# A change to a kernel

A Trainium2 kernel in raw Bass. Each change is traced through the code before it is run; then its result is given, and at the end why.

## The inputs

From the reference program:

~~~python
D_MODEL = 1024
BATCH = 1
SEQ = 512
DEPTH = 2
GRID_W = 64
CTX_LEN = 256
EPS = 1e-6
F32 = jnp.float32
A_HEADS = 4
A_HEAD_DIM = 64
A_WIDTH = A_HEADS * A_HEAD_DIM
A_CHUNK = 128
B_HEADS = 8
B_NOPE = 64
B_ROPE = 32
B_QK = B_NOPE + B_ROPE
B_V = 64
B_WIDTH = B_HEADS * B_V
B_Q_RANK = 256
B_KV_RANK = 128
B_QBLOCK = 128
ROPE_THETA = 10000.0
C_HEADS = 4
C_DK = 64
C_DV = 64
C_KWIDTH = C_HEADS * C_DK
C_WIDTH = C_HEADS * C_DV
C_CHUNK = 64
D_MIX = A_WIDTH + B_WIDTH + C_WIDTH
IN_SPLITS = (A_WIDTH, A_WIDTH, B_Q_RANK, B_KV_RANK, B_ROPE, C_KWIDTH, C_KWIDTH, C_KWIDTH, C_WIDTH, C_WIDTH)
D_IN = sum(IN_SPLITS)
SPLIT_IDX = tuple(sum(IN_SPLITS[:i + 1]) for i in range(len(IN_SPLITS) - 1))
P_HEADS = 8
P_KEY_DIM = 256
P_N_KEYS = 128
P_N_EXPERTS = P_N_KEYS * P_N_KEYS
P_TOPK = 16
P_TOKEN_BLOCK = 128
kernel_name = 'hybrid_dit_gmlp_mla_hgrn2_peer'
_drawn_inputs = setup_inputs
def setup_inputs(seed: int = 0) -> dict:
    key = jax.random.key(seed)
    ks = jax.random.split(key, 26)
    def nrm(k, shape, scale=1.0):
        return jax.random.normal(k, shape, dtype=F32) * scale
    def gain(k, shape):
        return 1.0 + 0.02 * jax.random.normal(k, shape, dtype=F32)
    return {
        'x': nrm(ks[0], (BATCH, SEQ, D_MODEL)),
        'c': nrm(ks[1], (BATCH, D_MODEL)),
        'ctx': nrm(ks[2], (BATCH, CTX_LEN, D_MODEL)),
        'c_ctx': nrm(ks[3], (D_MODEL,)),
        'ln1_w': gain(ks[4], (DEPTH, D_MODEL)),
        'ln2_w': gain(ks[5], (DEPTH, D_MODEL)),
        'w_mod': nrm(ks[6], (DEPTH, D_MODEL, 6 * D_MODEL), 0.5 * D_MODEL ** -0.5),
        'b_mod': nrm(ks[7], (DEPTH, 6 * D_MODEL), 0.02),
        'w_in': nrm(ks[8], (DEPTH, D_MODEL, D_IN), D_MODEL ** -0.5),
        'w_out': nrm(ks[9], (DEPTH, D_MIX, D_MODEL), D_MIX ** -0.5),
        'a_norm_w': gain(ks[10], (DEPTH, A_WIDTH)),
        'a_w_s': nrm(ks[11], (DEPTH, A_HEADS, A_CHUNK, A_CHUNK), A_CHUNK ** -0.5),
        'a_b_s': gain(ks[12], (DEPTH, A_HEADS, A_CHUNK)),
        'b_q_norm_w': gain(ks[13], (DEPTH, B_Q_RANK)),
        'b_w_uq': nrm(ks[14], (DEPTH, B_Q_RANK, B_HEADS * B_QK), B_Q_RANK ** -0.5),
        'b_kv_norm_w': gain(ks[15], (DEPTH, B_KV_RANK)),
        'b_w_ukv': nrm(ks[16], (DEPTH, B_KV_RANK, B_HEADS * (B_NOPE + B_V)), B_KV_RANK ** -0.5),
        'b_q_head_norm_w': gain(ks[17], (DEPTH, B_QK)),
        'b_k_head_norm_w': gain(ks[18], (DEPTH, B_QK)),
        'c_lb_logits': nrm(ks[19], (DEPTH, 2, C_KWIDTH)),
        'c_out_norm_w': gain(ks[20], (DEPTH, C_DV)),
        'p_w_q': nrm(ks[21], (DEPTH, D_MODEL, P_HEADS * P_KEY_DIM), D_MODEL ** -0.5),
        'p_sub_keys': nrm(ks[22], (DEPTH, P_HEADS, 2, P_N_KEYS, P_KEY_DIM // 2), (P_KEY_DIM // 2) ** -0.5),
        'p_u': nrm(ks[23], (DEPTH, P_N_EXPERTS, D_MODEL), D_MODEL ** -0.5),
        'p_v': nrm(ks[24], (DEPTH, P_N_EXPERTS, D_MODEL), 1.0),
    }
def setup_inputs(seed=0):
    import zlib
    import numpy as np
    out = dict(_drawn_inputs(seed))
    spreads = {}
    factors = {'a_norm_w': 2.968,
     'a_b_s': 3.076,
     'b_q_norm_w': 7.634,
     'b_kv_norm_w': 4.848,
     'b_q_head_norm_w': 7.867,
     'b_k_head_norm_w': 6.51,
     'c_out_norm_w': 3.658}
    for name, (base, spread) in spreads.items():
        noise = np.random.default_rng([zlib.crc32(name.encode()), seed]).standard_normal(out[name].shape)
        drawn = base * np.exp(spread * noise) if base else spread * noise
        out[name] = __import__('jax').numpy.asarray(drawn.astype(out[name].dtype))
    for name, factor in factors.items():
        out[name] = (out[name] * factor).astype(out[name].dtype)
    return out
~~~

## The kernel

This version passes the check below. Parts that the changes do not touch are left out, as marked.

~~~python
from collections import defaultdict
from contextlib import ExitStack
import numpy as np
import concourse.bass as bass
from concourse import mybir
P = 128
DEPTH = 2
D = 1024
KD = D // P
NCTX, NLAT = 256, 512
T = NCTX + NLAT
NTT = T // P
# ... lines 13 to 19 left out
AX = mybir.AxisListType
LAT, CTX = (NCTX, NLAT, 0), (0, NCTX, 1)
BH, BN, BR, BV = 8, 64, 32, 64
BQK = BN + BR
# ... lines 24 to 29 stand in the diff
MOD_FIRST = 2 * KD
MOD_LATER = DEPTH * MOD_TILES - MOD_FIRST
MOD_OWN, MOD_NEXT = (32, 16), (24, 8)
OWN0 = (MOD_FIRST, MOD_FIRST + MOD_OWN[0] + MOD_NEXT[0])
NEXT0 = tuple(n + m for n, m in zip(OWN0, MOD_OWN))
assert NEXT0[-1] + MOD_NEXT[-1] == DEPTH * MOD_TILES
# ... lines 36 to 41 left out
N_TILES = DEPTH * LAYER_TILES
# ... lines 43 to 58 left out
GATHERED = (((0, P), (P, P), (NCTX, HALF)), ((NCTX, P), (NCTX + P, HALF)))
# ... lines 60 to 82 left out
    def upto(self, sem, k=1):
        self.n[sem] += k
        return self.at(sem, self.n[sem])
# ... lines 86 to 95 left out
def build_program(nc, mod_pairs, mod_tiles, tiles, x_in, consts, params, bmod, cond, cond_rows, arow, aws, bw, keys, lblog, rope, expert_pairs, rows0, rows1, gates, out):
    sem_ctx = ExitStack()
    def semaphore(name):
        return sem_ctx.enter_context(nc.semaphore(name))
# ... lines 100 to 122 left out
    psum_V_full = semaphore("psum_V_full")
    psum_V_free = semaphore("psum_V_free")
# ... lines 125 to 130 left out
    dve_chain = semaphore("dve_chain")
# ... lines 132 to 153 left out
    khat_ready = semaphore("khat_ready")
    gx_exp = semaphore("gx_exp")
    khT_ready = semaphore("khT_ready")
    states_zero = semaphore("states_zero")
# ... lines 158 to 166 stand in the diff
    o_root = semaphore("o_root")
    units_done = semaphore("units_done")
    o_normed = semaphore("o_normed")
    bw_landed = semaphore("bw_landed")
# ... lines 171 to 207 left out
    def place(name, shape, dt=F32, offset=None):
        size = int(np.prod(shape[1:])) * 4
        if offset is None:
            offset = at[0]
            at[0] += (size + 31) // 32 * 32
        return nc.alloc_sbuf_tensor_at(name, shape, dt, offset=offset)
    xT = place("xT", [P, KD, T])
    raw = place("raw", [P, RAW, D])
    SH = at[0]
    split_hi = place("split_hi", [P, SPLIT, KD, P], F32R)
    split_lo = place("split_lo", [P, SPLIT, KD, P], F32R)
    HB = at[0]
    h_hi = place("h_hi", [P, KD, T], F32R)
    h_lo = place("h_lo", [P, KD, T], F32R)
    CW = consts.shape[1]
    cst = place("cst", [P, CW])
    mod = place("mod", [P, DEPTH * MOD_TILES, 2])
    modA = place("modA", [P, DEPTH, 2, KD, 2])
    par = place("par", [P, DEPTH, NPAR])
    bm = place("bm", [P, DEPTH * MOD_TILES])
    lb = place("lb", [P, 8, 4])
    c_raw = place("c_raw", [P, KD, 2])
    small = place("small", [P, 160])
    first_key = place("first_key", [P, 4, 2])
    ident2 = place("ident2", [P, HALF])
    RB = at[0]
    assert RB + 75520 <= nc.sbuf_usable_end, (RB + 75520, nc.sbuf_usable_end)
    def in_r(name, offset, shape, dt=F32):
        assert offset + int(np.prod(shape[1:])) * 4 <= nc.sbuf_usable_end - RB, name
        return place(name, shape, dt, RB + offset)
    o = [0]
    def const(w):
        o[0] += w
# ... lines 241 to 247 stand in the diff
    a_bias = in_r("a_bias", 73472, [P, 2, P])
    a_norm = in_r("a_norm", 74496, [P, 256])
    mod_w = [place("mod_w%d" % m, [P, 2, KD, P], F32, SH + 8192 * m) if m < 2 else
             in_r("mod_w%d" % m, 15360 + 8192 * (m - 2), [P, 2, KD, P]) for m in range(MOD_SLOTS)]
# ... lines 252 to 258 left out
    ci = in_r("ci", 27648, [P, NTT, 256])
    cq = in_r("cq", 33792, [P, 2, T])
    lf = in_r("lf", 39936, [P, 4, T])
    kk = in_r("kk", 52224, [P, 4, T])
    cb_f = in_r("cb_f", 0, [P, 2, T])
# ... lines 264 to 275 stand in the diff
    lvls = (place("lvl0", [P, 2, NLB, P], F32, SH), place("lvl1", [P, 2, NLB, P], F32, SH + 8192),
            place("lvl2", [P, 2, NLB, P], F32, HL + 12288))
    def halves(ap, offset, m, step):
        return bass.AP(ap.tensor, ap.offset + offset, [list(ap.ap[0]), [2 * m, P // (2 * m)], [step, 2], [1, m]])
    o_sq = in_r("o_sq", 24576, [P, T])
    o_rt = in_r("o_rt", 70656, [P, T])
    w_uq = place("w_uq", [P, 2048 + 1024], F32, SH + 18432)
    bc = in_r("bc", 27648, [P, 4, T])
    pt = in_r("pt", 39936, [P, PT_SLOTS, 2, NLAT])
    vt = place("vt", [P, NTT, BH // 2, 3 * BV], F32, SH)
    qn = in_r("qn", 52224, [P, 2, T])
    kn = in_r("kn", 58368, [P, 2, T])
    q_sq = place("q_sq", [P, T], F32, HL + 18432)
    k_sq = place("k_sq", [P, T], F32, HL + 21504)
    q_raw = place("q_raw", [P, T], F32, HL)
    q_rot = place("q_rot", [P, T], F32, HL + 3072)
    k_raw = place("k_raw", [P, T], F32, HL + 6144)
    h_rt = place("h_rt", [P, 2, T], F32, HL + 9216)
    sums = in_r("sums", 64512, [P, 2, T])
    cond_r = place("cond_r", [P, 2, D], F32, SH + 18432)
    mod_prod = place("mod_prod", [P, D], F32, SH + 18432 + 8192)
    cond_late = in_r("cond_late", 0, [P, 2, D])
    prod_late = in_r("prod_late", 8192, [P, D])
    mod_sum = place("mod_sum", [P, MOD_OWN[0], 2], F32, SH + 18432 + 12288)
# ... lines 300 to 335 left out
    W_hi, W_lo, gel, g_in, rows = [], [], [], [], []
# ... lines 337 to 344 left out
    psV = nc.alloc_psum_tensor("psV", [P, 4, 512], F32)
    psA = nc.alloc_psum_tensor("psA", [P, 4, 512], F32)
    def resident(q):
        return psV[:, q] if q < 4 else psA[:, q - 3]
    def y_bank(j, c):
        return psV[:, 0] if j == 2 else psA[:, 2 * j + c]
    IN0 = [l * LAYER_TILES for l in range(DEPTH)]
# ... lines 352 to 358 left out
    def recurrence_units(l):
        return [(hp, s, tt, tt == (s + n) // P - 1) for hp in range(2) for s, n, _ in segs_of(l, False)
                for tt in range(s // P, (s + n) // P)]
# ... lines 362 to 365 left out
        l, t = divmod(n, LAYER_TILES)
        assert t < PLAIN_TILES
        return l * PLAIN_TILES + t
    block = sem_ctx.enter_context(nc.Block())
# ... lines 370 to 375 stand in the diff
        tile_n = [0]
        passed = [0]
        fresh = [None]
        def mm(out_, lhsT, rhs, start, stop, last=False):
            ins = nc.tensor.matmul(out_, lhsT, rhs, start=start, stop=stop)
            if passed[0] and not last:
                ins.then_inc(tile_passed, passed[0])
                passed[0] = 0
            return ins
# ... lines 385 to 390 left out
        def three(out_, a_hi, a_lo, b_hi, b_lo, start, stop):
            mm(out_, a_hi, b_hi, start, False)
            mm(out_, a_hi, b_lo, False, False)
            return mm(out_, a_lo, b_hi, False, stop, last=stop)
        def feature_tile(ring, segs, banks=2):
            w = next_tile()
            ps, full, free = (psA, psum_A_full, psum_A_free) if ring == "A" else (psV, psum_V_full, psum_V_free)
# ... lines 398 to 422 left out
        def sum_rows(segs, matrix, src, steps=1, rows=P):
            f = seen.bank(psum_A_free)
            pe.wait_ge(psum_A_free, seen.upto(psum_A_free, 2))
            for b, (s, n, _) in enumerate(segs):
                for k in range(steps):
                    ins = mm(psA[0:rows, f + b, 0:n], matrix, src(k)[:, s:s + n], k == 0, k == steps - 1,
                             last=k == steps - 1)
            ins.then_inc(psum_A_full, 2)
        def modulation():
            f = seen.bank(psum_V_free)
            pe.wait_ge(psum_V_free, seen.upto(psum_V_free, 4))
# ... lines 434 to 439 left out
            ins.then_inc(psum_V_full, 4)
# ... lines 441 to 469 left out
                    feature_tile("V", own)
                    held[l].append(seen.n[psum_V_free])
                elif p not in (5, 9):
                    feature_tile("A", both if p < 4 or p in (10, 13) else own)
# ... lines 474 to 476 left out
        def gated_mlp(l):
# ... lines 478 to 480 left out
            for hp in range(2):
                f = seen.bank(psum_V_free)
                pe.wait_ge(psum_V_free, seen.upto(psum_V_free, 2))
# ... lines 484 to 490 left out
                ins.then_inc(psum_V_full, 2)
        def hgrn(l):
# ... lines 493 to 504 left out
            for i in range(NTT - 1):
                f = seen.bank(psum_V_free)
                pe.wait_ge(psum_V_free, seen.upto(psum_V_free, 2))
                for d in range(2):
                    c = (chunk_f, chunk_b)[d][i]
                    for t in range(2):
                        dt = 2 * d + t
                        ins = mm(psV[:, f, dt * P:(dt + 1) * P], khT[:, c, dt], ci[:, c, t * P:(t + 1) * P],
                                 True, True, last=dt == 3)
                ins.then_inc(psum_V_full, 2)
            pe.wait_ge(qexp_ready, seen.upto(qexp_ready))
            pe.wait_ge(state_ready, seen.upto(state_ready))
            def scores(u):
                hp, _, tt, _ = units[u]
                lvl = lvls[u % 3]
# ... lines 520 to 536 stand in the diff
                t = tt - s // P
                own_tokens = slice(tt * P, (tt + 1) * P)
                o_ = psA[:, fo, t * P:(t + 1) * P]
                ins = mm(o_, states[:, hp, tt], lf[:, hp, own_tokens], True, False, last=True)
# ... lines 541 to 555 stand in the diff
                    out_full[l].append(seen.n[psum_A_free])
                    pe.sem_inc(att_used, 1)
                else:
                    ins.then_inc(att_used, 1)
            units = recurrence_units(l)
            scores(0)
            pe.wait_ge(psum_V_full, seen.n[psum_V_free])
            pe.sem_inc(unit_passed, 1)
            for u, (_, s, tt, _) in enumerate(units):
                if u + 1 < len(units):
                    scores(u + 1)
                if tt == s // P:
                    fo = seen.bank(psum_A_free)
                    out_bank[l].append(fo)
                    pe.wait_ge(psum_A_free, seen.upto(psum_A_free, 2))
                output(u, fo)
        def attention(l):
# ... lines 573 to 576 left out
            def project_q(h):
                f = seen.bank(psum_A_free)
                pe.wait_ge(psum_A_free, seen.upto(psum_A_free, 2))
                for b, (s, n, _) in enumerate(own):
# ... lines 581 to 613 left out
            def turned_scores(h, s, n, j):
                f = seen.bank(psum_A_free)
                pe.wait_ge(psum_A_free, seen.upto(psum_A_free, 2))
                for b in range(2):
                    c = (2 * j + b) * P
                    ins = mm(psA[:, f + b, 0:n], kn[0:BQK + 1, h % 2, c:c + P], qn[0:BQK + 1, h % 2, s:s + n], True, True,
                             last=True)
# ... lines 621 to 633 left out
            pe.wait_ge(psum_V_free, seen.n[psum_V_free] + 4)
# ... lines 635 to 644 left out
            for h in range(-1, BH):
# ... lines 646 to 684 left out
                last = (0, NCTX, 0) if context else (s1, n1, 2)
# ... lines 686 to 697 left out
                feature_tile("V", segs)
# ... lines 699 to 702 left out
        def route(l):
            segs = segs_of(l, False)
            pe.wait_ge(keys_landed, seen.upto(keys_landed, 16))
            def score(t):
                pe.wait_ge(q_ready, seen.upto(q_ready))
                f = seen.bank(psum_V_free)
                pe.wait_ge(psum_V_free, seen.upto(psum_V_free, 2))
# ... lines 710 to 713 left out
                ins.then_inc(psum_V_full, 2)
            for t in range(WQ_TILES):
                feature_tile("A", segs)
# ... lines 717 to 729 left out
            pe.wait_ge(psum_V_free, seen.upto(psum_V_free, 2))
# ... lines 731 to 748 left out
            pe.sem_inc(psum_V_full, 2)
            for n in range(EX0[l], EX0[l] + EXPERT_TILES, 2):
                seen.n[raw_landed[n % RAW]] += 16
        def build_gates(l):
            tb0, tb1 = gate_blocks(l)
            assert not passed[0]
            with pe.Fori(0, (tb1 - tb0) // 2) as i:
                seen.enter(i, {oh_ready: 2 * GROUPS, oh_first: 2 * GROUPS, oh_last: GROUPS, psum_A_free: 2 * GROUPS})
                for g in range(2 * GROUPS):
# ... lines 758 to 763 left out
                    for j in range(4):
                        ins = mm(psA[:, f, j * P:(j + 1) * P], onehot[:, g % 4, 1, j], onehot[:, g % 4, 0, j], True, True,
                                 last=True)
# ... lines 767 to 770 left out
        def experts(l):
# ... lines 772 to 782 left out
            def apply_v(w, c, part, first=False, end=False):
                for i in part:
                    k, a, b, q, c0 = pieces[i]
# ... lines 786 to 823 left out
            pe.wait_ge(psum_V_free, seen.n[psum_V_free] + 4)
# ... lines 825 to 838 left out
            for j, (_, count) in enumerate(GATHERED[l]):
                for k in range(KD):
                    y_ = y_token(j)[:, k]
                    c0 = k * count
# ... lines 843 to 852 left out
        pe.sem_inc(psum_V_free, 4)
# ... lines 854 to 865 left out
        pe.wait_ge(psum_V_full, seen.n[psum_V_free])
    @block.sync
    def _(sp):
        seen = Counts()
# ... lines 870 to 939 left out
    def _(pool):
        seen = Counts()
# ... lines 942 to 950 left out
        a_weights(0)
        for b in range(2):
            seen.n[g_stored[b]] = 16
        for l in range(DEPTH):
# ... lines 955 to 960 stand in the diff
                pool.dma_start(cond_late[:], cond_rows).then_inc(cond_landed, 16)
            pool.wait_ge(mix_ready, seen.upto(mix_ready, KD))
            pool.dma_start(keysT[:], keys[l]).then_inc(keys_landed, 16)
            tb0, tb1 = gate_blocks(l)
# ... lines 965 to 968 left out
            def first_one_hots(i, last):
                for g in range(2 * GROUPS):
                    pool.wait_ge(oh_passed, seen.at(oh_passed, base + g - 2 + (2 * GROUPS * steps if last else 0)))
                    pool.wait_ge(pool_chain, seen.upto(pool_chain))
                    if not last:
# ... lines 974 to 1003 left out
            last = len(GATHERED[l]) - 1
# ... lines 1005 to 1020 left out
    def _(act):
        seen = Counts()
        seen.n[psum_A_free] = 4
        A = nc.scalar.activation
        splits = [0]
        def split_to(end):
            while splits[0] < end:
# ... lines 1028 to 1033 left out
                A(split_hi[:, n % SPLIT].rearrange("p k n -> p (k n)"), raw[:, n % RAW, :], ACT.Copy).then_inc(hi_done, 1)
# ... lines 1035 to 1065 left out
        def copy_pair(f, segs, fn, dst, rows=slice(0, P), src_rows=None, **kw):
# ... lines 1067 to 1070 left out
        def token_values(dst, segs):
            for s, n, _ in segs:
                f = seen.bank(psum_A_full)
                act.wait_ge(psum_A_full, seen.upto(psum_A_full, 2))
                A(dst[:, s // P:(s + n) // P, :].rearrange("p t c -> p (t c)"), pair(f)[:, 0:2 * n], ACT.Copy).then_inc(psum_A_free, 2)
                act.wait_ge(psum_A_free, seen.upto(psum_A_free, 2))
        def in_projection(l):
# ... lines 1078 to 1130 left out
            for t in range(2):
                copy_pair(banks[t], own, ACT.Copy, au[:, t]).then_inc(psum_A_free, 2)
                act.wait_ge(psum_A_free, seen.upto(psum_A_free, 2))
            for t in range(2):
                f, full = held[l][2 * t:2 * t + 2]
                act.wait_ge(psum_V_full, full)
                for b, (s, n, _) in enumerate(own):
                    ins = A(cg[:, t, s:s + n], psV[:, f + b, 0:n], ACT.Silu)
                ins.then_inc(psum_V_free, 2)
                act.wait_ge(psum_V_free, full + 4)
# ... lines 1141 to 1161 left out
        def hgrn(l):
            for tt in range(NTT):
                f = seen.bank(psum_A_full)
                act.wait_ge(psum_A_full, seen.upto(psum_A_full, 2))
                A(khT[:, tt].rearrange("p d n -> p (d n)"), psA[:, f, :], ACT.Copy).then_inc(psum_A_free, 2)
                act.wait_ge(psum_A_free, seen.upto(psum_A_free, 2))
            act.sem_inc(khT_ready, 1)
            for d, part in enumerate((cb_f, cb_b)):
                ins = A(lf[:, 2 * d:2 * d + 2], part[:], ACT.Exp)
            ins.then_inc(gx_exp, 1)
            act.wait_ge(gx_exp, seen.upto(gx_exp))
# ... lines 1173 to 1178 stand in the diff
            units = recurrence_units(l)
            decays(0)
            for u, (hp, s, tt, end) in enumerate(units):
                if u + 1 < len(units):
                    decays(u + 1)
                if end:
                    seen.n[psum_A_full] += 2
                    seen.n[psum_A_free] += 2
        def attention(l):
            own, both = segs_of(l, False), segs_of(l, True)
            t0 = own[-1][0]
            act.wait_ge(units_done, seen.upto(units_done))
            A(k_sq[64:96, :], krx[64:96, 0, :], ACT.Square).then_inc(kr_squared, 1)
            act.wait_ge(kr_squared, seen.upto(kr_squared))
            def project_q(h):
# ... lines 1194 to 1197 left out
                for b, (s, n, _) in enumerate(own):
                    A(q_raw[0:BQK, s:s + n], psA[0:BQK, f + b, 0:n], ACT.Copy)
                    A(q_sq[0:BQK, s:s + n], psA[0:BQK, f + b, 0:n], ACT.Square)
                    ins = A(q_rot[64:96, s:s + n], psA[96:128, f + b, 0:n], ACT.Copy)
                ins.then_inc(psum_A_free, 2)
                act.wait_ge(psum_A_free, seen.upto(psum_A_free, 2))
            def project_k(h):
                f = seen.bank(psum_A_full)
                act.wait_ge(psum_A_full, seen.upto(psum_A_full, 2))
                for b, (s, n, _) in enumerate(both):
                    A(k_raw[0:BN, s:s + n], psA[0:BN, f + b, 0:n], ACT.Copy)
# ... lines 1209 to 1212 left out
            def roots(hp=None):
# ... lines 1214 to 1225 left out
                if hp is not None:
                    f = seen.bank(psum_A_full)
                    act.wait_ge(psum_A_full, seen.upto(psum_A_full, 2))
                    if l or hp:
                        act.wait_ge(o_normed, 2 * l + hp)
# ... lines 1231 to 1317 left out
        def mix_high(chunks):
            for k in chunks:
                act.wait_ge(mix_lo, seen.upto(mix_lo))
                A(h_hi[:, k, T0[0]:T], mixF[:, k, T0[0]:T], ACT.Copy).then_inc(mix_ready, 1)
                act.wait_ge(mix_ready, seen.upto(mix_ready))
        def route(l):
            segs = segs_of(l, False)
            for t in range(WQ_TILES):
# ... lines 1326 to 1328 left out
                copy_pair(f, segs, ACT.Copy, q_hp[:, t % 2]).then_inc(psum_A_free, 2)
                act.wait_ge(psum_A_free, seen.upto(psum_A_free, 2))
                act.sem_inc(q_ready, 1)
            for j in range(len(GATHERED[l])):
                f = seen.bank(psum_A_full)
                act.wait_ge(psum_A_full, seen.upto(psum_A_full, 2))
                A(h_token(j), as_h(psA[:, f:f + 2, :].rearrange("p b n -> p (b n)"), j), ACT.Copy).then_inc(psum_A_free, 2)
                act.wait_ge(psum_A_free, seen.upto(psum_A_free, 2))
            act.sem_inc(htok_ready, 1)
            for tt in route_order(l):
# ... lines 1339 to 1345 left out
                A(idxT[:, :, tt * P:(tt + 1) * P],
                                psA[:, f, 0:384].rearrange("p (j t) -> p j t", j=3), ACT.Copy).then_inc(psum_A_free, 1)
# ... lines 1348 to 1352 left out
        def build_gates(l):
# ... lines 1354 to 1362 left out
            def move_gates(i, count):
                for b in range(2):
                    act.wait_ge(g_stored[b], seen.at(g_stored[b], seen.n[g_stored[b]]))
                    seen.n[g_stored[b]] += 16
                    for g in range(b * GROUPS, (b + 1) * GROUPS):
# ... lines 1368 to 1373 left out
                        A(g_buf[:, b, :, 4 * (g - b * GROUPS):4 * (g - b * GROUPS) + 4],
                          psA[:, f, :].rearrange("p (t i) -> p i t", t=4), ACT.Copy).then_inc(psum_A_free, 1)
# ... lines 1376 to 1379 left out
            A(minus_gate[:, start:tb1 * TB], idxT[:, 2, start:tb1 * TB], ACT.Copy, scale=-1.0).then_inc(act_chain, 1)
# ... lines 1381 to 1389 left out
        def experts(l):
# ... lines 1391 to 1396 left out
            def high(c, s):
# ... lines 1398 to 1400 left out
                A(W_hi[l][:, c], gel[l][:, c], ACT.Copy).then_inc(whi_ready, 1)
            unit = [0]
            def weigh(count):
                for _ in range(count):
# ... lines 1405 to 1412 left out
                    A(w, w, ACT.Copy, scale=pick_g[:, u:u + 1]).then_inc(pick_gated, 1)
# ... lines 1414 to 1470 left out
    def _(dve):
        seen = Counts()
        seen.n[psum_V_free] = 4
        V = nc.vector
        splits = [0]
        def split_one():
# ... lines 1477 to 1483 left out
            V.tensor_tensor(split_lo[:, n % SPLIT].rearrange("p k n -> p (k n)"), raw[:, n % RAW, :],
                            split_hi[:, n % SPLIT].rearrange("p k n -> p (k n)").bitcast(F32), ALU.subtract).then_inc(lo_done, 1)
# ... lines 1486 to 1539 left out
        def value_squares(l):
            t0 = segs_of(l, False)[-1][0] // P
            dve.wait_ge(av_squared, seen.upto(av_squared))
            V.tensor_reduce(small[:, 4 * t0:24], av_sq[:, t0:].rearrange("p t (h c) -> p (t h) c", c=64), AX.X, ALU.add).then_inc(a_sums, 1)
            dve.wait_ge(a_sums, seen.upto(a_sums))
        def value_norm(l):
# ... lines 1546 to 1548 left out
            V.tensor_tensor(v4, v4, small[:, 24 + 4 * t0:48].unsqueeze(2).broadcast_to([P, 24 - 4 * t0, 64]), ALU.mult).then_inc(dve_chain, 1)
            dve.wait_ge(dve_chain, seen.upto(dve_chain))
            dve.wait_ge(aw_landed, seen.upto(aw_landed, 48))
            V.tensor_tensor(av[:, t0:], av[:, t0:], a_norm[:].unsqueeze(1).broadcast_to([P, NTT - t0, 256]), ALU.mult).then_inc(vn_ready, 1)
# ... lines 1553 to 1568 left out
        def in_projection(l):
# ... lines 1570 to 1583 left out
            for sem in (psum_V_full, psum_V_free):
                seen.n[sem] += 4
        def gated_mlp(l):
            segs = segs_of(l, False)
            for hp in range(2):
                f = seen.bank(psum_V_full)
                dve.wait_ge(psum_V_full, seen.upto(psum_V_full, 2))
                for b, (s, n, _) in enumerate(segs):
                    ins = V.tensor_tensor(mixF[:, hp, s:s + n].rearrange("p (t c) -> p t c", c=P),
                                          psV[:, f + b, 0:n].rearrange("p (t c) -> p t c", c=P),
                                          a_bias[:, hp].unsqueeze(1).broadcast_to([P, n // P, P]), ALU.add)
                ins.then_inc(psum_V_free, 2)
                dve.wait_ge(psum_V_free, seen.upto(psum_V_free, 2))
            t0 = segs[-1][0]
            V.tensor_tensor(mixF[:, 0:2, t0:T], mixF[:, 0:2, t0:T], au[:, :, t0:T], ALU.mult)
        def hgrn(l):
            own = segs_of(l, False)
            units = recurrence_units(l)
            def log_decays(u):
                hp, _, tt, _ = units[u]
# ... lines 1604 to 1618 stand in the diff
            log_decays(0)
            log_decays(1)
            gated_mlp(l)
            V.tensor_tensor(kk_sum[:], kk[:, 0:2], kk[:, 2:4], ALU.add).then_inc(dve_chain, 1)
            dve.wait_ge(dve_chain, seen.upto(dve_chain))
# ... lines 1624 to 1632 left out
            for d in range(2):
                ins = V.tensor_tensor(lf[:, 2 * d:2 * d + 2, t0:T], lf[:, 2 * d:2 * d + 2, t0:T], cq[:, :, t0:T], ALU.mult)
# ... lines 1635 to 1637 left out
            for i in range(NTT - 1):
                f = seen.bank(psum_V_full)
                dve.wait_ge(psum_V_full, seen.upto(psum_V_full, 2))
                for d in range(2):
                    order = chunk_f if d == 0 else chunk_b
                    c, nxt = order[i], order[i + 1]
                    for t in range(2):
                        dt = 2 * d + t
                        for r in (slice(0, 64), slice(64, 128)):
                            ins = V.scalar_tensor_tensor(
                                states[r, dt, nxt, r], states[r, dt, c, r], small[r, 52 + 6 * dt + c:53 + 6 * dt + c],
                                psV[r, f, dt * P + r.start:dt * P + r.stop], ALU.mult, ALU.add)
                ins.then_inc(psum_V_free, 2)
                dve.wait_ge(psum_V_free, seen.upto(psum_V_free, 2))
            dve.sem_inc(state_ready, 1)
            def decayed(u):
                hp, _, tt, _ = units[u]
                lvl = lvls[u % 3]
                c0 = tt * P
                dve.wait_ge(lvl_exp, seen.upto(lvl_exp))
                for li, m in enumerate(LEVELS):
                    k3 = halves(lvl[:, 0, li], 0, m, m)
                    V.tensor_tensor(k3, k3, halves(kk[:, hp, c0:c0 + P], 0, m, 2 * T + m), ALU.mult)
                V.tensor_tensor(lvl[:, 1], lvl[:, 1], cq[:, hp, c0:c0 + P].unsqueeze(1).broadcast_to([P, NLB, P]),
                                ALU.mult).then_inc(qk_ready, 1)
                dve.wait_ge(qk_ready, seen.upto(qk_ready))
# ... lines 1664 to 1678 stand in the diff
                if not end:
                    return
                f = out_bank[l][groups[0]]
                groups[0] += 1
                n = (tt + 1) * P - s
                dve.wait_ge(psum_A_full, out_full[l][groups[0] - 1])
                o_ = mixF[:, 6 + hp, s:s + n]
                V.tensor_copy(o_, psA[:, f, 0:n]).then_inc(dve_chain, 1)
                dve.wait_ge(dve_chain, seen.upto(dve_chain))
                V.tensor_tensor(o_, o_, psA[:, f + 1, 0:n], ALU.add).then_inc(psum_A_free, 2)
# ... lines 1689 to 1699 left out
            dve.wait_ge(att_used, seen.upto(att_used, 2))
            collect(len(units) - 1)
            dve.wait_ge(unit_passed, seen.upto(unit_passed, 3))
            dve.sem_inc(units_done, 1)
        def attention(l):
# ... lines 1705 to 1721 left out
            V.tensor_tensor(krx[R, 0], krx[R, 0], krx[R, 1], ALU.add).then_inc(dve_chain, 1)
            dve.wait_ge(dve_chain, seen.upto(dve_chain))
            N = slice(0, 64)
            def project(h, part):
# ... lines 1726 to 1732 left out
                else:
# ... lines 1734 to 1736 left out
                    V.tensor_tensor(q_raw[R, t0:T], q_raw[R, t0:T], q_rot[R, t0:T], ALU.add).then_inc(dve_chain, 1)
# ... lines 1738 to 1741 left out
            def row_max(b, q):
# ... lines 1743 to 1748 left out
                V.tensor_reduce(dst, src, AX.X, ALU.max, negate=True).then_inc(negmax_ready, 1)
                dve.wait_ge(negmax_ready, seen.upto(negmax_ready))
            def divide(hp):
                dve.wait_ge(acc_free, 1 + l * BH + 2 * hp + 2)
# ... lines 1753 to 1759 left out
            def modulate(h, call):
# ... lines 1761 to 1770 left out
                V.tensor_tensor_reduce(w, w, cond_late[:, 1], 1.0, 0.0, ALU.mult, ALU.add, mod_sum[:, i, 1:2]).then_inc(mod_passed, 1)
# ... lines 1772 to 1804 left out
            V.tensor_tensor(mod[:, n, :], mod_sum[:, 0:MOD_OWN[l]], bm[:, n].unsqueeze(2).broadcast_to([P, MOD_OWN[l], 2]),
                            ALU.add).then_inc(dve_chain, 1)
# ... lines 1807 to 1811 left out
        def mix_split(l, chunks):
            t0 = segs_of(l, False)[-1][0]
            for k in chunks:
# ... lines 1815 to 1818 left out
                V.tensor_tensor(h_lo[:, k, t0:T], mixF[:, k, t0:T], mix_r[:, i, t0:T].bitcast(F32), ALU.subtract).then_inc(mix_lo, 1)
                dve.wait_ge(mix_lo, seen.upto(mix_lo))
        def add_gated(l, part, k, f, segs, banks=2):
# ... lines 1822 to 1824 left out
            ins.then_inc(psum_V_free, banks)
            dve.wait_ge(psum_V_free, seen.upto(psum_V_free, banks))
        def x_signal():
            dve.sem_inc(x_ready, 1)
        def route(l):
            segs = segs_of(l, False)
            tts = [(b, tt, tt - s // P) for b, (s, n, _) in enumerate(segs) for tt in range(s // P, (s + n) // P)]
            for t in range(WQ_TILES):
                split_to(min(WQ0[l] + t + 3, EX0[l]))
                f = seen.bank(psum_V_full)
                dve.wait_ge(psum_V_full, seen.upto(psum_V_full, 2))
# ... lines 1836 to 1844 left out
                ins.then_inc(psum_V_free, 2)
                dve.wait_ge(psum_V_free, seen.upto(psum_V_free, 2))
# ... lines 1847 to 1857 left out
            for tt in route_order(l):
# ... lines 1859 to 1902 left out
                V.tensor_tensor(best[:], best[:], small[:, 128:136].unsqueeze(2).broadcast_to([P, PH, TOPK]), ALU.subtract).then_inc(cand_raw, 1)
                dve.wait_ge(cand_raw, seen.upto(cand_raw))
                for two in range(2):
                    V.tensor_tensor(eq[:], ab_f[:, two].unsqueeze(2).broadcast_to([P, P, TOPK]),
                                             iota16.unsqueeze(1).broadcast_to([P, P, TOPK]), ALU.is_equal).then_inc(dve_chain, 1)
                    dve.wait_ge(dve_chain, seen.upto(dve_chain))
                    e4 = eq[:].rearrange("p (h k) a -> p h k a", h=PH)
                    V.tensor_tensor(e4, e4, sit[:, :, two, :].unsqueeze(2).broadcast_to([P, PH, TOPK, TOPK]), ALU.mult).then_inc(dve_chain, 1)
                    dve.wait_ge(dve_chain, seen.upto(dve_chain))
                    V.tensor_tensor(eq_sum[:, :, 0:8], eq[:, :, 0:8], eq[:, :, 8:16], ALU.add).then_inc(dve_chain, 1)
                    dve.wait_ge(dve_chain, seen.upto(dve_chain))
                    V.tensor_tensor(eq_sum[:, :, 8:12], eq_sum[:, :, 0:4], eq_sum[:, :, 4:8], ALU.add).then_inc(dve_chain, 1)
                    dve.wait_ge(dve_chain, seen.upto(dve_chain))
                    V.tensor_tensor(eq_sum[:, :, 12:14], eq_sum[:, :, 8:10], eq_sum[:, :, 10:12], ALU.add).then_inc(dve_chain, 1)
                    dve.wait_ge(dve_chain, seen.upto(dve_chain))
                    V.tensor_tensor(sel[:, two], eq_sum[:, :, 12], eq_sum[:, :, 13], ALU.add).then_inc(dve_chain, 1)
                    dve.wait_ge(dve_chain, seen.upto(dve_chain))
                dve.wait_ge(cand_exp, seen.upto(cand_exp))
                V.tensor_reduce(small[:, 136:144], best[:], AX.X, ALU.add).then_inc(dve_chain, 1)
# ... lines 1922 to 1925 left out
                if tt in starts:
                    j = starts.index(tt)
                    count = GATHERED[l][j][1]
                    half = slice(0, count)
                    h1 = PH * count // P
                    for part, (i_, g_) in enumerate(((pick_i[half, j * PICKS:j * PICKS + count], pick_g[half, j * PICKS:j * PICKS + count]),
                                                     (spare_i[half], spare_g[half]))[0:P // count]):
                        c0 = slice(part * count, (part + 1) * count)
                        hs = slice(part * h1, (part + 1) * h1)
# ... lines 1935 to 1941 left out
                V.tensor_tensor(sel[:, 2].rearrange("p (h k) -> p h k", h=PH), best[:],
                                small[:, 136:144].unsqueeze(2).broadcast_to([P, PH, TOPK]), ALU.mult).then_inc(sel_ready, 1)
                dve.wait_ge(sel_ready, seen.upto(sel_ready))
            f = seen.bank(psum_V_full)
            dve.wait_ge(psum_V_full, seen.upto(psum_V_full, 2))
            n = slice(NEXT0[l], NEXT0[l] + MOD_NEXT[l])
            V.tensor_tensor(mod[:, n, :], psV[:, f, 0:2 * MOD_NEXT[l]].rearrange("p (n j) -> p n j", j=2),
                            bm[:, n].unsqueeze(2).broadcast_to([P, MOD_NEXT[l], 2]), ALU.add).then_inc(psum_V_free, 2)
            dve.wait_ge(psum_V_free, seen.upto(psum_V_free, 2))
# ... lines 1951 to 1970 left out
        def experts(l):
# ... lines 1972 to 1980 left out
            def low(c, s):
                dve.wait_ge(whi_ready, seen.upto(whi_ready))
                V.tensor_tensor(W_lo[l][:, c], gel[l][:, c], W_hi[l][:, c].bitcast(F32),
                                ALU.subtract).then_inc(w_ready, 1)
# ... lines 1985 to 1987 left out
            def dot(u):
# ... lines 1989 to 1992 left out
                V.tensor_tensor_reduce(row, row, h_token(j), 1.0, 0.0, ALU.mult, ALU.add, pick_w[:, u:u + 1]).then_inc(dot_done, 1)
# ... lines 1994 to 2051 left out
            for j, (t0, count) in enumerate(GATHERED[l]):
                dve.wait_ge(y_full, seen.upto(y_full))
                which = 0 if t0 >= NCTX else 1
                for k in range(KD):
                    c0 = k * count
# ... lines 2057 to 2070 left out
        V.tensor_tensor(lb[:, 4, :], lb[:, 1, :], lb[:, 2, :], ALU.subtract).then_inc(dve_chain, 1)
# ... lines 2072 to 2084 left out
        V.tensor_tensor(mod[:, n:MOD_FIRST, :], mod_sum[:, 0:MOD_FIRST - n],
                        bm[:, n:MOD_FIRST].unsqueeze(2).broadcast_to([P, MOD_FIRST - n, 2]), ALU.add).then_inc(dve_chain, 1)
        dve.wait_ge(dve_chain, seen.upto(dve_chain))
        f = seen.bank(psum_V_full)
        dve.wait_ge(psum_V_full, seen.upto(psum_V_full, 4))
        V.tensor_tensor(mod[:, 0:n, :], psV[:, f, 0:2 * n].rearrange("p (n j) -> p n j", j=2),
                        bm[:, 0:n].unsqueeze(2).broadcast_to([P, n, 2]), ALU.add).then_inc(psum_V_free, 4)
        dve.wait_ge(psum_V_free, seen.upto(psum_V_free, 4))
        def norm_scales(l, w):
            name = ("ln1", "ln2")[w]
            scale = mod[:, l * MOD_TILES + w * 24 + 8:l * MOD_TILES + w * 24 + 16, :]
            V.scalar_tensor_tensor(modA[:, l, w], scale, 1.0,
                                   par[:, l, PAR[name]:PAR[name] + 8].unsqueeze(2).broadcast_to([P, KD, 2]),
                                   ALU.add, ALU.mult).then_inc(dve_chain, 1)
            dve.wait_ge(dve_chain, seen.upto(dve_chain))
        dve.wait_ge(lb_exp, seen.upto(lb_exp))
        V.tensor_tensor(lb[:, 2, :], lb[:, 3, :], lb[:, 4, :], ALU.add).then_inc(dve_chain, 1)
# ... lines 2102 to 2108 left out
        for l in range(DEPTH):
# ... lines 2110 to 2115 left out
            for t in range(OUT_TILES):
                split_to(OUT0[l] + t + 3)
                f = seen.bank(psum_V_full)
                dve.wait_ge(psum_V_full, seen.upto(psum_V_full, 2))
# ... lines 2120 to 2128 left out
def shape_constants():
    p = np.arange(P)
    ident = np.eye(P)
    ones = np.ones((P, P))
    bones = (p[:, None] // 64 == p[None, :] // 64).astype(float)
# ... lines 2134 to 2140 stand in the diff
    masks[:, NLB - 1] = np.tile(s == t, (2, 1))
    resets = np.broadcast_to((np.arange(T + 1) % P != 0)[None, :], (P, T + 1))
    f32 = np.float32
    n = np.arange(NLAT)
# ... lines 2145 to 2149 left out
    rope = np.zeros((BR, 2, 2, T))
# ... lines 2151 to 2153 left out
    parts = [ident, ones, bones, iota, iota16, masks.reshape(P, -1), resets]
    return np.ascontiguousarray(np.concatenate(parts, axis=1).astype(f32)), rope.reshape(BR, 4, T).astype(f32)
# ... lines 2156 to 2165 left out
    A = np.asarray
# ... lines 2167 to 2242 left out
~~~

## The check

Each version is built for the chip and then run in the instruction-level simulator with its race detector on. The run must end, and the outputs must be finite and agree with the reference within bounds. A version can fail by a data race, a semaphore race, a deadlock, NaN or inf, wrong values, a read of memory that it has not written, or a refusal by the build. The simulator fills memory that was never written with NaN and refuses most reads of bytes that still belong to an earlier tile.

## Change 1, to the kernel above

~~~diff
--- before.py
+++ after.py
@@ -24,6 +24,7 @@
 PH, NK, TOPK = 8, 128, 16
 LEVELS = (64, 32, 16, 8, 4, 2, 1)
 NLB = 7
+SLOTS = NLB + 1
 TB = 32
 NTB = T // TB
 MOD_TILES = 6 * KD
@@ -158,9 +159,9 @@
     state_ready = semaphore("state_ready")
     qexp_ready = semaphore("qexp_ready")
     lvl_raw = semaphore("lvl_raw")
+    lvl_raw_b = semaphore("lvl_raw_b")
     lvl_exp = semaphore("lvl_exp")
     qk_ready = semaphore("qk_ready")
-    att_ready = semaphore("att_ready")
     att_used = semaphore("att_used")
     unit_passed = semaphore("unit_passed")
     osq_ready = semaphore("osq_ready")
@@ -241,7 +242,7 @@
         return cst[:, o[0] - w:o[0]]
     ident, ones, bones, iota = const(P), const(P), const(P), const(P)
     iota16 = const(TOPK)
-    masks = const(NLB * 64).rearrange("p (l t) -> p l t", l=NLB)
+    masks = const(SLOTS * 64).rearrange("p (l t) -> p l t", l=SLOTS)
     resets = const(T + 1)
     assert o[0] == CW
     a_wsT = in_r("a_wsT", 71424, [P, 4, P])
@@ -264,12 +265,11 @@
     cb_b = in_r("cb_b", 64512, [P, 2, T])
     cb = [cb_f[:, 0], cb_f[:, 1], cb_b[:, 0], cb_b[:, 1]]
     av_sq = in_r("av_sq", 12288, [P, NTT, 256])
-    attm = in_r("attm", 70656, [P, 2, NLB, 64])
+    attm = in_r("attm", 70656, [P, 2, 2, SLOTS, 64])
     kk_sum = in_r("kk_sum", 6144, [P, 2, T])
     mixF = place("mixF", [P, KD, T], F32, HB)
     HL = HB + KD * T * 4
     au = place("au", [P, 2, T], F32, HB + 6144)
-    att = place("att", [P, 2, 2, 2, 64], F32, HB + 6144)
     cg = place("cg", [P, 2, T], F32, HB + 12288)
     states = place("states", [P, 4, NTT, P], F32, HL)
     khT = place("khT", [P, NTT, 4, P], F32, HL + 12288)
@@ -370,6 +370,7 @@
     held = [[] for _ in range(DEPTH)]
     out_full = [[] for _ in range(DEPTH)]
     out_bank = [[] for _ in range(DEPTH)]
+    score_full = [[] for _ in range(DEPTH)]
     @block.tensor
     def _(pe):
         seen = Counts()
@@ -520,17 +521,19 @@
                 pe.wait_ge(qk_ready, seen.upto(qk_ready))
                 f = seen.bank(psum_V_free)
                 pe.wait_ge(psum_V_free, seen.upto(psum_V_free, 2))
-                for hd in range(2):
-                    r = slice(64 * hd, 64 * hd + 64)
-                    for half in range(2):
-                        hs = slice(64 * half, 64 * half + 64)
-                        other = slice(64 - 64 * half, 128 - 64 * half)
-                        cs = slice(tt * P + 64 * half, tt * P + 64 * half + 64)
-                        for li in range(1, NLB):
-                            mm(psV[hs, f + hd, (li - 1) * 64:li * 64], lvl[r, 0, li, hs], lvl[r, 1, li, hs], True, True)
-                        mm(psV[hs, f + hd, 384:448], kk_sum[r, hp, cs], cq[r, hp, cs], True, True)
-                        ins = mm(psV[hs, f + hd, 448:512], lvl[r, 0, 0, hs], lvl[r, 1, 0, other], True, True,
-                                 last=hd == 1 and half == 1)
+                score_full[l].append(seen.n[psum_V_free])
+                corners = [(hd, half) for half in range(2) for hd in range(2)]
+                rows = [slice(64 * hd, 64 * hd + 64) for hd in range(2)]
+                for li in range(1, NLB):
+                    for hd, half in corners:
+                        mm(psV[rows[half], f + hd, (li - 1) * 64:li * 64], lvl[rows[hd], 0, li, rows[half]],
+                           lvl[rows[hd], 1, li, rows[half]], True, True)
+                for hd, half in corners:
+                    cs = slice(tt * P + 64 * half, tt * P + 64 * half + 64)
+                    mm(psV[rows[half], f + hd, 384:448], kk_sum[rows[hd], hp, cs], cq[rows[hd], hp, cs], True, True)
+                for hd, half in corners:
+                    ins = mm(psV[rows[half], f + hd, 448:512], lvl[rows[hd], 0, 0, rows[half]],
+                             lvl[rows[hd], 1, 0, rows[1 - half]], True, True, last=hd == 1 and half == 1)
                 ins.then_inc(psum_V_full, 2)
             def output(u, fo):
                 hp, s, tt, end = units[u]
@@ -541,15 +544,21 @@
                 if u + 1 < len(units):
                     ins.then_inc(unit_passed, 1)
                 mm(o_, states[:, 2 + hp, tt], lf[:, 2 + hp, own_tokens], False, False)
-                pe.wait_ge(att_ready, seen.upto(att_ready))
-                for hd in range(2):
+                pe.wait_ge(psum_V_free, score_full[l][u] + 4)
+                corners = [(hd, half) for half in range(2) for hd in range(2)]
+                for li in range(NLB):
+                    for hd, half in corners:
+                        h = 2 * hp + hd
+                        hs = slice(64 * half, 64 * half + 64)
+                        c0 = t * P + 64 * half
+                        mm(psA[64 * hd:64 * hd + 64, fo + half, c0:c0 + 64], ci[hs, tt, h * 64:(h + 1) * 64],
+                           attm[hs, u % 2, hd, li], half == 1 and li == 0, half == 1 and li == NLB - 1, last=True)
+                for hd, half in corners:
                     h = 2 * hp + hd
-                    for half in range(2):
-                        hs = slice(64 * half, 64 * half + 64)
-                        for far in range(2):
-                            c0 = t * P + 64 * (half ^ far)
-                            ins = mm(psA[64 * hd:64 * hd + 64, fo + half, c0:c0 + 64], ci[hs, tt, h * 64:(h + 1) * 64],
-                                     att[hs, u % 2, far, hd], half == 1, half == 1 or far == 1, last=True)
+                    hs = slice(64 * half, 64 * half + 64)
+                    c0 = t * P + 64 * (1 - half)
+                    ins = mm(psA[64 * hd:64 * hd + 64, fo + half, c0:c0 + 64], ci[hs, tt, h * 64:(h + 1) * 64],
+                             attm[hs, u % 2, hd, NLB], half == 1, True, last=True)
                 if end:
                     ins.then_inc(psum_A_full, 2)
                     pe.wait_ge(psum_A_full, seen.n[psum_A_free])
@@ -955,6 +964,19 @@
             pool.wait_ge(proj_ready, seen.upto(proj_ready))
             pool.memset(states[:], 0.0).then_inc(states_zero, 1)
             pool.dma_start(w_uq[:], bw[l]).then_inc(bw_landed, 16)
+            units_before = sum(len(recurrence_units(j)) for j in range(l))
+            for u, (hp, _, tt, _) in enumerate(recurrence_units(l)):
+                lvl = lvls[u % 3]
+                if u == 2:
+                    pool.wait_ge(state_ready, l + 1)
+                if u >= 3:
+                    pool.wait_ge(unit_passed, units_before + u - 2)
+                b = cb[2 + hp][:, tt * P:(tt + 1) * P]
+                for li, m in enumerate(LEVELS):
+                    ref = b.rearrange("p (b t) -> p b t", t=2 * m)[:, :, m:m + 1]
+                    ins = nc.gpsimd.tensor_tensor(halves(lvl[:, 1, li], 0, m, m - NLB * P), halves(b, 0, m, m),
+                                                  ref.unsqueeze(2).broadcast_to([P, P // (2 * m), 2, m]), ALU.subtract)
+                ins.then_inc(lvl_raw_b, 1)
             pool.wait_ge(units_done, seen.upto(units_done))
             pool.dma_start(bc[64:96], rope).then_inc(rope_landed, 16)
             if MOD_OWN[l]:
@@ -1173,6 +1195,7 @@
             def decays(u):
                 lvl = lvls[u % 3]
                 act.wait_ge(lvl_raw, seen.upto(lvl_raw))
+                act.wait_ge(lvl_raw_b, seen.upto(lvl_raw_b))
                 A(lvl[:, 0], lvl[:, 0], ACT.Exp, scale=-1.0)
                 A(lvl[:, 1], lvl[:, 1], ACT.Exp).then_inc(lvl_exp, 1)
                 act.wait_ge(lvl_exp, seen.upto(lvl_exp))
@@ -1604,15 +1627,11 @@
                 lvl = lvls[u % 3]
                 if u >= 3:
                     dve.wait_ge(unit_passed, seen.upto(unit_passed))
+                b = cb[hp][:, tt * P:(tt + 1) * P]
                 for li, m in enumerate(LEVELS):
-                    for d in range(2):
-                        b = cb[2 * d + hp][:, tt * P:(tt + 1) * P]
-                        b3 = b.rearrange("p (b t) -> p b t", t=2 * m)
-                        ref = b3[:, :, m - 1:m] if d == 0 else b3[:, :, m:m + 1]
-                        to_k_then_q = halves(lvl[:, 0, li], 0, m, NLB * P + m)
-                        to_q_then_k = halves(lvl[:, 1, li], 0, m, m - NLB * P)
-                        ins = V.tensor_tensor(to_k_then_q if d == 0 else to_q_then_k, halves(b, 0, m, m),
-                                              ref.unsqueeze(2).broadcast_to([P, P // (2 * m), 2, m]), ALU.subtract)
+                    ref = b.rearrange("p (b t) -> p b t", t=2 * m)[:, :, m - 1:m]
+                    ins = V.tensor_tensor(halves(lvl[:, 0, li], 0, m, NLB * P + m), halves(b, 0, m, m),
+                                          ref.unsqueeze(2).broadcast_to([P, P // (2 * m), 2, m]), ALU.subtract)
                 ins.then_inc(lvl_raw, 1)
                 dve.wait_ge(lvl_raw, seen.upto(lvl_raw))
             dve.wait_ge(proj_ready, seen.upto(proj_ready))
@@ -1664,15 +1683,11 @@
             def scores(u):
                 f = seen.bank(psum_V_full)
                 dve.wait_ge(psum_V_full, seen.upto(psum_V_full, 2))
-                V.tensor_tensor(attm[:], psV[:, f:f + 2, 0:448].rearrange("p h (l t) -> p h l t", l=NLB),
-                                masks.unsqueeze(1).broadcast_to([P, 2, NLB, 64]), ALU.mult).then_inc(dve_chain, 1)
-                dve.wait_ge(dve_chain, seen.upto(dve_chain))
                 if u >= 2:
                     dve.wait_ge(att_used, seen.upto(att_used))
-                V.tensor_copy(att[:, u % 2, 1], psV[:, f:f + 2, 448:512]).then_inc(psum_V_free, 2)
-                V.tensor_reduce(att[:, u % 2, 0], attm[:].rearrange("p h l t -> p h t l"), AX.X, ALU.add).then_inc(att_ready, 1)
+                V.tensor_tensor(attm[:, u % 2], psV[:, f:f + 2].rearrange("p h (l t) -> p h l t", l=SLOTS),
+                                masks.unsqueeze(1).broadcast_to([P, 2, SLOTS, 64]), ALU.mult).then_inc(psum_V_free, 2)
                 dve.wait_ge(psum_V_free, seen.upto(psum_V_free, 2))
-                dve.wait_ge(att_ready, seen.upto(att_ready))
             groups = [0]
             def collect(u):
                 hp, s, tt, end = units[u]
@@ -2134,7 +2149,7 @@
     iota = np.broadcast_to(p[None, :], (P, P))
     iota16 = np.broadcast_to(np.arange(TOPK)[None, :], (P, TOPK))
     s, t = np.arange(64)[:, None], np.arange(64)[None, :]
-    masks = np.zeros((P, NLB, 64))
+    masks = np.ones((P, SLOTS, 64))
     for li, m in enumerate(LEVELS[1:]):
         same = s // (2 * m) == t // (2 * m)
         masks[:, li] = np.tile(same & (s // m % 2 != t // m % 2), (2, 1))
~~~

### Trace

1. The hunks in order.
- `SLOTS = 8`; semaphore `lvl_raw_b` is added and `att_ready` removed.
- `masks` grows to [P, 8, 64], so `cst` grows by 256 bytes and `RB` moves up by 256.
- `attm` goes from [P, 2, 7, 64] to [P, 2, 2, 8, 64] at RB+70656; `att` is removed.
- `score_full` is a new list.
- PE `scores`: same matmuls into `psV` banks f and f+1, reordered by level.
- PE `output`: waits on `psum_V_free` instead of `att_ready`; sums the levels by accumulation in `psA` banks fo and fo+1.
- Pool: new loop reads `cb[2 + hp]`, writes `lvls`, waits on `state_ready` and `unit_passed`, increments `lvl_raw_b`.
- ACT `decays`: also waits on `lvl_raw_b`.
- DVE `log_decays`: keeps only d = 0.
- DVE `scores`: one multiply into `attm[:, u % 2]`.
- Host: `masks` starts as ones, so slot 7 passes the far block unmasked.

2. Space. `attm` is now 2·2·8·64·4 = 8192 bytes and covers RB+70656 to RB+78848. The printed asserts are `RB + 75520 <= nc.sbuf_usable_end` and the one in `in_r`, which now needs 78848 bytes above RB. The total cannot be formed, because RAW, SPLIT, NPAR and HALF are in omitted lines. A refusal here is possible and is not shown by the printed lines.

3. Who else lives in 70656 to 78848? In the printed lines, `a_wsT` (71424–73472), `a_bias` (73472–74496), `a_norm` (74496–75520) and `o_rt` (70656–73728). The old `attm` ended at 74240 and already overlapped `a_wsT` and `a_bias`. Is the new overlap with `a_norm` ordered? DVE reads `a_norm` in `value_norm` and `a_bias` in `gated_mlp`. Both come before DVE `scores`, with `dve_chain` waits between them. The reload by `a_weights` for layer 1 is in omitted lines.

4. The Pool loop, unit 0, layer 0. The only wait ahead of it is `pool.wait_ge(proj_ready, seen.upto(proj_ready))`. For u = 0 and u = 1 neither `if u == 2` nor `if u >= 3` fires. Pool reads `cb_b` and writes `lvl0` (SH) and `lvl1` (SH+8192). Who writes `cb_b` before that? In DVE `hgrn` the printed order is `dve.wait_ge(proj_ready, ...)`, then lines 1619–1621 `log_decays(0)`, `log_decays(1)`, `gated_mlp(l)`. The old hunk covers lines 1604–1618, and counting its old lines gives 15, ending at the `proj_ready` wait. So no instruction stands between that wait and `log_decays(0)`, and the DVE reads `cb` directly after it. The writer of `cb` is in omitted lines. If it is a DVE scan in `in_projection`, Pool is covered only when `proj_ready` follows it; the printed lines do not decide this.

5. Pool and DVE write the same `lvl` tensor. For level li with half-width m, DVE writes `halves(lvl[:, 0, li], 0, m, NLB * P + m)`: the first half of each block in plane 0 and the second half in plane 1. Pool writes `halves(lvl[:, 1, li], 0, m, m - NLB * P)`: the first half in plane 1 and the second half in plane 0. With m = 1, DVE has even columns of plane 0 and Pool the odd ones. The elements are disjoint, though interleaved. ACT waits on both semaphores before `A(lvl[:, 0], ...)`.

6. Slot 2. `lvl2` sits at HL+12288, on top of `khT`. Pool waits for `state_ready` ≥ l+1, which DVE raises after `dve.wait_ge(psum_V_free, ...)` of the last state update. That update followed `psum_V_full` of the last `khT` matmul, so the read of `khT` is finished.

7. Slot reuse for u ≥ 3. In each layer `unit_passed` gets one increment after `scores(0)` and one in `output(u)` for each u+1 < n, so n per layer. Layer 0, u = 3 waits for 1, which follows `pe.wait_ge(psum_V_full, ...)` after `scores(0)`. For u = 4 it waits for 2, attached to the first matmul of `output(0)`, issued after `scores(1)`. The Trainium skill, "TensorE: Matmul & The Clock Gate", states that matmuls start and end in program order, so slot 1 has been read. For layer 1 the offset `units_before` equals the layer-0 count, matching the DVE tally of n−3 waits plus the final 3.

8. Can `lvl_raw_b` be met by different increments? Only Pool increments it, once per unit. Pool does not wait on its own increment, whereas DVE does `dve.wait_ge(lvl_raw, ...)` after each one. The increments of u = 0 and u = 1 are both in flight while ACT waits for 1. The increment hangs on the li = 6 instruction alone, and the six before it carry none. The Trainium skill, "GPSIMD Engine Reference", says each Q7 core serves its own 16 partitions and starts the next instruction when it finishes its share, and an instruction completes when all eight cores are done. So completion of li = 6 covers li = 0 to 5, and value 1 means unit 0. A stricter detector could still flag this.

9. The `output` wait. `score_full[l][u] + 4` matches the offset in `act.wait_ge(psum_V_free, full + 4)`. It is reached by DVE's multiply for unit u, which writes `attm[:, u % 2]`. DVE overwrites that slot at u+2 only after `att_used`; the end-of-segment path raises it after the `psum_A_full` wait.

10. Accumulation bits, bank fo (half 0). The state matmul has start=True and clears the bank on all quadrants, setting columns t·128 to t·128+127. Half-0 matmuls have start False: seven levels add at c0 = t·128, and the far block adds at t·128+64. Earlier t data stays in place.

11. Bank fo+1 (half 1), head hd. At li = 0 start=True clears the bank on partitions 64·hd to 64·hd+63 and writes t·128+64. The two heads occupy different quadrants, so hd = 1 does not clear hd = 0. Levels 1–6 add. The far matmul starts again at t·128, clearing bits after the near group is finished; the data remains, as the Trainium skill, "PSUM — Partial Sum Buffer", states. The sums equal the removed `tensor_reduce`.

12. Row tiles. In `scores` the row tile is `rows[hd]` and the bank f+hd, so different row tiles go to different banks. In `output` the row tile is `hs` and the bank fo+half. The full-height `states` matmul precedes half-0 tiles into bank fo; a semaphore wait lies between them as before, now on `psum_V_free`.

13. Legality and progress. Pool operands are SBUF only, fp32, four dimensions. The `bw_landed` DMA is issued before the loop, and Pool's u = 2 wait depends on DVE, ACT and PE work that needs no unit of this loop from Pool. ACT's order of `decays(0)` after the `gx_exp` step is unchanged, so no cycle forms.

14. Weighing. No fault is certain from the printed lines. Possible ones, by time met: the space assert for 78848 bytes, the Pool read of `cb_b` behind `proj_ready` alone, the enlarged `attm` overlap with `a_norm`. The riskiest new access is Pool's read of `cb_b` and write of `lvl0` and `lvl1` at u = 0 and 1, resting on `pool.wait_ge(proj_ready, ...)`, the same wait that directly precedes the DVE's read. The forecast is a pass, with a data race or a refusal as the main alternatives.

Verdict before the run: it passes the check (chance of passing: 62 in 100).

### Result

The version passed the check. It also gave the right result on a Trainium2 chip.

## Why change 1 passed

A near version failed with a data race:

~~~text
PsumBankConflict: PSUM bank conflict (core 0): DVE READ(psV) and the earlier Activation READ(psV) both use PSUM bank 2, partitions 0-31, and nothing orders them: the earlier instruction is Activation instruction #116 and engine DVE is only synchronized with Activation instructions through #115.
Prior Instruction I-12398 : ACT Activation wait:S[psum_V_full]>=24 out=[dt.float32@far_att_94_set:[[256, 128], [1, 128]]] in=[dt.float32@psV_set+1472:[[2048, 128], [512, 2], [1, 64]], 0, 1, 0] func=ActivationFunctionType.Copy  update:S[far_ready]++1
[cut]
~~~

From that version to this one (the hunks that bear on the fault; 7 others are left out):

~~~diff
--- before.py
+++ after.py
@@ -563,5 +559,5 @@
                     c0 = t * P + 64 * (1 - half)
                     ins = mm(psA[64 * hd:64 * hd + 64, fo + half, c0:c0 + 64], ci[hs, tt, h * 64:(h + 1) * 64],
-                             far_att[hs, u % 2, hd], half == 1, True, last=True)
+                             attm[hs, u % 2, hd, NLB], half == 1, True, last=True)
                 if end:
                     ins.then_inc(psum_A_full, 2)
@@ -1205,16 +1201,8 @@
                 act.wait_ge(lvl_exp, seen.upto(lvl_exp))
             units = recurrence_units(l)
-            units_before = sum(len(recurrence_units(j)) for j in range(l))
-            def far_scores(u):
-                f = score_bank[l][u]
-                act.wait_ge(psum_V_full, score_full[l][u])
-                if u >= 2:
-                    act.wait_ge(att_used, units_before + u - 1)
-                A(far_att[:, u % 2], psV[:, f:f + 2, 448:512], ACT.Copy).then_inc(far_ready, 1)
             decays(0)
             for u, (hp, s, tt, end) in enumerate(units):
                 if u + 1 < len(units):
                     decays(u + 1)
-                far_scores(u)
                 if end:
                     seen.n[psum_A_full] += 2
@@ -1698,6 +1686,6 @@
                 if u >= 2:
                     dve.wait_ge(att_used, seen.upto(att_used))
-                V.tensor_tensor(attm[:, u % 2], psV[:, f:f + 2, 0:448].rearrange("p h (l t) -> p h l t", l=NLB),
-                                masks.unsqueeze(1).broadcast_to([P, 2, NLB, 64]), ALU.mult).then_inc(psum_V_free, 2)
+                V.tensor_tensor(attm[:, u % 2], psV[:, f:f + 2].rearrange("p h (l t) -> p h l t", l=SLOTS),
+                                masks.unsqueeze(1).broadcast_to([P, 2, SLOTS, 64]), ALU.mult).then_inc(psum_V_free, 2)
                 dve.wait_ge(psum_V_free, seen.upto(psum_V_free, 2))
             groups = [0]
@@ -2162,5 +2150,5 @@
     iota16 = np.broadcast_to(np.arange(TOPK)[None, :], (P, TOPK))
     s, t = np.arange(64)[:, None], np.arange(64)[None, :]
-    masks = np.zeros((P, NLB, 64))
+    masks = np.ones((P, SLOTS, 64))
     for li, m in enumerate(LEVELS[1:]):
         same = s // (2 * m) == t // (2 * m)
~~~

The most exposed place is the evacuation of the score banks `psV[:, f:f + 2]`. The rule comes from the Trainium skill, "PSUM — Partial Sum Buffer": two engines on one bank × quadrant at once collide, reads against reads and disjoint columns included. The message applies the same rule.

The near version split the evacuation. ACT ran `A(far_att[:, u % 2], psV[:, f:f + 2, 448:512], ACT.Copy)` after `act.wait_ge(psum_V_full, score_full[l][u])`, while DVE read `psV[:, f:f + 2, 0:448]` behind the same semaphore. Neither waited on the other. The message prints the ACT copy with input `psV_set+1472`, which is 2·512 + 448: bank 2, column 448. The DVE instruction is cut from the message; it is likely the mask multiply in `scores`.

This version leaves one reader. `V.tensor_tensor(attm[:, u % 2], psV[:, f:f + 2].rearrange("p h (l t) -> p h l t", l=SLOTS), ...)` takes all 8·64 = 512 columns of each bank. `masks = np.ones((P, SLOTS, 64))` leaves slot 7 at one, so the far block arrives unchanged in `attm[hs, u % 2, hd, NLB]`. The `psum_V_free` increment on that instruction both releases the banks and meets `pe.wait_ge(psum_V_free, score_full[l][u] + 4)`. Before the change, both reads of these banks were DVE instructions, so no second engine read them.

The trace in hindsight. Steps 9 to 11 rightly cleared the `score_full[l][u] + 4` wait and the accumulation bits in banks fo and fo+1. No step asked how many engines read the score banks, the point on which the near version failed; step 1 only recorded "one multiply".

Steps 2, 3 and 4 rested on left-out lines. The result settles them for this run: 78848 bytes above `RB` fit, and the detector flagged neither the `a_norm` overlap, nor Pool's read of `cb_b` behind `proj_ready`, nor the two `lvl_raw_b` increments of step 8. Step 12 closed the `states` matmul against the half-0 tiles on "as before"; that wait is met by DVE, not by that matmul's completion.

To carry over. When a change regroups or moves the evacuation of a PSUM bank, list every engine that reads the bank between its full and free semaphores. Two engines on one bank and quadrant need a wait between them even for reads of disjoint columns, and a single reader avoids the need.
